# A change to a kernel

A Trainium2 kernel in raw Bass. Each change is traced through the code before it is run; then its result is given, and at the end why.

## The inputs

From the reference program:

~~~python
D_MODEL = 1024
BATCH = 1
SEQ = 128
DEPTH = 2
DEC_BATCH = 1
DEC_SEQ = 512
PAST_LEN = 128
GRID_W = 64
N_EVEN = (DEPTH + 1) // 2
N_ODD = DEPTH // 2
HA_HEADS = 4
HA_DK = 128
HA_DV = 128
HA_W = HA_HEADS * HA_DK
CHUNK = 32
MLA_HEADS = 8
MLA_DN = 64
MLA_DR = 32
MLA_DV = 64
MLA_Q_RANK = 384
MLA_KV_RANK = 256
ROPE_BASE = 10000.0
Q_BLOCK = 128
AB_IN = 5 * HA_W + MLA_Q_RANK + MLA_KV_RANK + MLA_DR
AB_OUT = HA_HEADS * HA_DV + MLA_HEADS * MLA_DV
AB_SPLITS = (HA_W, 2 * HA_W, 3 * HA_W, 4 * HA_W, 5 * HA_W, 5 * HA_W + MLA_Q_RANK, 5 * HA_W + MLA_Q_RANK + MLA_KV_RANK)
SC_W = 512
SC_K = 3
CF_W = 512
CF_K = 31
CD_IN = 3 * SC_W + 2 * CF_W
CD_OUT = SC_W + CF_W
CD_SPLITS = (SC_W, 2 * SC_W, 3 * SC_W, 3 * SC_W + CF_W)
N_GROUPS = 4
EXP_PER_GROUP = 8
N_EXPERTS = N_GROUPS * EXP_PER_GROUP
EXP_FF = 128
TOP_K = 2
ALPHA = (2.0 * DEPTH) ** 0.25
BETA = (8.0 * DEPTH) ** -0.25
LN_EPS = 1e-5
RMS_EPS = 1e-6
F32 = jnp.float32
~~~

The reference program's inputs, by name, type and shape:

~~~text
x_prompt: float32 [1, 128, 1024]
x_sample: float32 [1, 512, 1024]
state_hgrn_fwd: float32 [1, 1, 4, 128, 128]
state_hgrn_bwd: float32 [1, 1, 4, 128, 128]
cache_mla_ckv: float32 [1, 1, 128, 256]
cache_mla_krope: float32 [1, 1, 128, 32]
c: float32 [1, 1024]
c_ctx: float32 [1024]
mod_w: float32 [2, 1024, 6144]
mod_b: float32 [2, 6144]
ln_g: float32 [2, 2, 1024]
ln_b: float32 [2, 2, 1024]
ab_w_in: float32 [1, 1024, 3232]
ab_w_out: float32 [1, 1024, 1024]
hgrn_lb_logits: float32 [2, 2, 512]
hgrn_norm_g: float32 [1, 128]
mla_q_norm_g: float32 [1, 384]
mla_w_uq: float32 [1, 384, 768]
mla_kv_norm_g: float32 [1, 256]
mla_w_ukv: float32 [1, 256, 1024]
cd_w_in: float32 [1, 1024, 2560]
cd_w_out: float32 [1, 1024, 1024]
sc_conv_w: float32 [1, 3, 512]
cf_conv_w: float32 [1, 31, 512]
cf_conv_b: float32 [1, 512]
cf_ln_g: float32 [1, 512]
cf_ln_b: float32 [1, 512]
moe_w_group: float32 [2, 1024, 4]
moe_w_expert: float32 [2, 1024, 32]
moe_w_gate: float32 [2, 32, 1024, 128]
moe_w_up: float32 [2, 32, 1024, 128]
moe_w_down: float32 [2, 32, 128, 1024]
~~~

## The kernel

This version passes the check below. Parts that the changes do not touch are left out, as marked.

~~~python
import concourse.bass as bass
from concourse import mybir
from contextlib import ExitStack
import numpy as np
D = 1024
KD = D // 128
NT = 5
NLAT = 512
NTOK = 640
CH = 32
HA, DK = 4, 128
MH, DN, DR, DV = 8, 64, 32, 64
QR, KVR = 384, 256
AB_IN = 5 * 512 + QR + KVR + DR
NE, NG, EG, FF = 32, 4, 8, 128
# ... lines 16 to 24 left out
NEXTRA = 4 * (((2 * NTOK) // (SL + 1) + 3) // 4)
# ... lines 26 to 28 left out
CONST_COLS = [("ident", 128), ("sel", 2), ("pidx", 1), ("mask_f", 128), ("mask_b", 128), ("tri", 128), ("ones", 192),
              ("iota", 128), ("reset", 160), ("perm", 128), ("cos", 512), ("sin", 512),
              ("first_slot", 32), ("extra_slot", 32), ("block_part", 32),
              ("pair_id", NCOL), ("iota_h", 128), ("scan_g", 20), ("scan_t", 160), ("quads", NEXTRA // 4)]
# ... lines 33 to 38 left out
NCONST = _at
def constants():
# ... lines 41 to 46 left out
    put("ident", slice(None), np.eye(128))
# ... lines 48 to 50 left out
    put("ones", slice(None), 1.0)
# ... lines 52 to 75 left out
    put("quads", slice(None), 4 * np.arange(NEXTRA // 4)[None, :])
# ... lines 77 to 81 left out
MOD_STEP = {5 * p + t: 4 * p + i for p in range(4) for i, t in enumerate((0, 1, 2, 4)) if p or t}
# ... lines 83 to 91 left out
def fill_groups():
    names = []
    for step in FILL_AT:
        for piece in step[0] + step[1]:
            name = piece[:-1] if piece[0] in ("fb", "fbc") else piece
            if name not in names:
                names.append(name)
    return {name: n for n, name in enumerate(names)}
CD_ORDER = (3, 4, 1, 2, 0)
CD_BEHIND = {(0, 1): [("mean",)], (0, 2): [("var", 0), ("var", 1)]}
TAP_ROUNDS = (7, 4, 2)
# ... lines 103 to 110 stand in the diff
        if l == 0:
            g += [(kind, 0, c) for kind, c in FIRST_MODS]
        if l == 0:
            g.append(("xT", 0, 0))
            for t in range(NT):
                g.append(("cq", t))
                if t == 0:
                    g.append(("xT", 0, 1))
                if t + 2 < NT:
                    g.append(("xT", 0, t + 2))
                g.append(("nT", t - 1 if t else NT))
                if t:
                    g.append(("v", t - 2 if t > 1 else 4))
# ... lines 124 to 129 left out
            for n, (p, t) in enumerate(steps):
                if n + 1 < len(steps):
                    g += both("s", *steps[n + 1])
                if n in KEY_STEP:
                    g.append(("kN", KEY_STEP[n]))
                if n in QUERY_STEP:
                    g.append(("qN", QUERY_STEP[n]))
                if n in (4, 5):
                    g.append(("qR" if n == 4 else "qP", 1))
                g += both("pt", p, t)
                if n in MOD_STEP:
                    g.append(("mod",) + ATTN_MODS[MOD_STEP[n]])
                if n - 1 in MOD_STEP and mod_result(*ATTN_MODS[MOD_STEP[n - 1]]):
                    g.append(mod_result(*ATTN_MODS[MOD_STEP[n - 1]]))
            for c in range(2):
                for j in range(4):
                    g.append(("hq", c, j))
                    if (c, j) == (0, 0):
                        g.append(("o", 3, 4))
                    if (c, j) in PROJ_MODS:
                        g.append(("mod",) + PROJ_MODS[c, j])
# ... lines 151 to 155 left out
                    g += [("cd", c, j)] + CD_BEHIND.get((c, j), [])
        for kind, t in OUT_ORDER:
            if kind != "oaT":
                g.append((kind, l, t))
# ... lines 160 to 167 stand in the diff
    ACT = mybir.ActivationFunctionType
    AX = mybir.AxisListType
    GROUP = psum_groups()
    FILL = fill_groups()
    ctx = ExitStack()
    with ctx:
        def sb(name, shape, dt=f32):
            return ctx.enter_context(nc.sbuf_tensor(name, shape, dt))
        def sem(name):
            return ctx.enter_context(nc.semaphore(name))
        C = sb("consts", [128, NCONST])
# ... lines 179 to 182 left out
        GR = sb("gate_rows", [128, 2048])
# ... lines 184 to 215 left out
        RI = sb("extra_pairs", [128, 1], i32)
        IXG = sb("gather_now", [128, 2], i32)
        IXY = sb("scatter_now", [128, 2], i32)
        PS = ctx.enter_context(nc.psum_tensor("ps", [128, 4, 1024], f32))
        def const(name, rows=slice(0, 128)):
            a, b = COFF[name]
            return C[rows, a:b]
        ident = const("ident")
# ... lines 224 to 226 left out
        YD = nc.dram_tensor("expert_rows", [2 * NTOK, D], f32).ap()
        slot_full = [sem(f"slot_full{i}") for i in range(4)]
        slot_free = [sem(f"slot_free{i}") for i in range(4)]
# ... lines 230 to 246 left out
        fill_full, fill_free = sem("fill_full"), sem("fill_free")
# ... lines 248 to 254 left out
        rt_hot, d_lnb, wr_folded, rows_ready = sem("rt_hot"), sem("d_lnb"), sem("wr_folded"), sem("rows_ready")
# ... lines 256 to 265 left out
        def moe_sems(l):
            names = ["xw0", "xw1", "xwd0", "xwd1", "g0", "g1", "t", "xa", "xv", "gu", "sg", "hid", "ht", "hc",
                     "down", "ya", "yv", "s0", "s1", "s_ix", "pool_passed", "x_slot"]
# ... lines 269 to 271 left out
        pair_down = [sem(f"pair_down{i}") for i in range(4)]
        gathered = [sem(f"gathered{i}") for i in (2, 3)]
        d_r5 = sem("d_r5")
        z_ready, y_half = sem("z_ready"), sem("y_half")
# ... lines 276 to 303 stand in the diff
            return bank(b)
        def pair_bank(u):
            return bank(2 + u % 2)
        def result_bank(u, half):
            return bank(4 + 2 * (u % 2) + half)
        def at_least(eng, which, value):
            if not isinstance(value, int) or value > 0:
                eng.wait_ge(which, value)
# ... lines 312 to 392 left out
        GATE_ROW, NORM_ROWS = GR[0:1, :], GR[32:33, :]
# ... lines 394 to 417 left out
        WITEM["rows",] = {"last": ("xT", 0, NT - 1)}
        def item(name, s, last, parts):
            words_in[s] += 16 * len(parts)
            WITEM[name] = {"slot": s, "value": words_in[s], "parts": parts, "last": last, "before": in_slot[s]}
            in_slot[s] = name
            items.append(name)
# ... lines 424 to 441 left out
        for a, (l, c) in enumerate(ATTN_MODS):
# ... lines 443 to 458 left out
        for n, c in enumerate(CD_ORDER):
# ... lines 460 to 466 left out
        def weights(pe, *name):
            it = WITEM[name]
            pe.wait_ge(w_full[it["slot"]], it["value"])
            return slot3(it["slot"])
        NP0 = NE // 2
# ... lines 472 to 483 left out
        def _(sp):
            sp.dma_start(C[:, 0:NFIRST], A["consts"][:, 0:NFIRST]).then_inc(d_const, 16)
# ... lines 486 to 493 left out
            def load_parts(l):
                for i in range(2):
                    sp.wait_ge(d_mr[i], 64 * (4 * l + 4))
                at_least(sp, d_mod, MOD_DMAS * l)
# ... lines 498 to 512 left out
            def load_item(n):
# ... lines 514 to 516 left out
                for dst, src in it["parts"]:
                    sp.dma_start(dst, src).then_inc(w_full[it["slot"]], 16)
# ... lines 519 to 532 left out
            for l in range(2):
                m = MS[l]
                lo, hi = (0, N_ITEMS0) if l == 0 else (N_ITEMS0, len(items))
                for n in range(lo, hi):
# ... lines 537 to 552 left out
                    if n == 5:
                        sp.dma_start(X[:, 1:4, :], xs[:, 1:4, :]).then_inc(d_x[1], 16)
                        sp.dma_start(X[:, 4, :], A["x_prompt"][0]).then_inc(d_x[1], 16)
                        sp.dma_start(C[:, NFIRST:NCONST], A["consts"][:, NFIRST:NCONST]).then_inc(d_const_b, 16)
                    if items[n] == ("wo", 1, 0):
                        load_folds(1)
                    if n == N_ITEMS0 + 2:
                        sp.wait_ge(d_mod, MOD_DMAS * 2)
                        emptied(sp, "gate", 0, 1)
# ... lines 562 to 567 left out
                if l == 0:
# ... lines 569 to 572 left out
                    sp.wait_ge(fill_full, len(FILL))
# ... lines 574 to 579 left out
                for u in range(NP0):
# ... lines 581 to 583 left out
                    at_least(sp, m["down"], u - 3)
# ... lines 585 to 588 left out
                quads = sp.value_load(RI[0:1, 0:1], min_val=0, max_val=NEXTRA // 4)
                with sp.If(quads > 0):
                    with sp.Fori(0, quads) as j:
# ... lines 592 to 606 left out
        def _(pool):
# ... lines 608 to 649 left out
            for l in range(2):
# ... lines 651 to 683 left out
                def second_norm_rows():
                    pool.wait_ge(x_ready, 10 * l + 5)
                    filled(pool, "xT", 1, 2)
                    pool.dma_start(LNR[:, 0, :], A["ln_g"][l, 1].partition_broadcast(128)).then_inc(d_lnb, 16)
                    pool.dma_start(LNR[:, 1, :], A["ln_b"][l, 1].partition_broadcast(128)).then_inc(d_lnb, 16)
# ... lines 689 to 697 left out
                pool.dma_start(GATE_ROW, MODD[l, 3:4].rearrange("i g c -> i (g c)")).then_inc(d_r5, 16)
                if l:
                    pool.dma_start(NORM_ROWS[:, 0:1024], A["ln_g"][l, 1:2, :]).then_inc(d_lnb, 16)
                    pool.dma_start(NORM_ROWS[:, 1024:2048], A["ln_b"][l, 1:2, :]).then_inc(d_lnb, 16)
                for u in range(NP0):
# ... lines 703 to 707 left out
                    if u < NP0 - 2:
                        gather(u % 4, TIY[:, 0, u + 4:u + 5])
                    pool.wait_ge(m["ya"], u + 1)
                    pool.wait_ge(m["yv"], u + 1)
                    if u in (NP0 - 4, NP0 - 3):
                        pool.sem_inc(m["x_slot"], 1)
                    at_least(pool, m[f"s{par}"], 16 * (u // 2))
                    scatter(par, TIY[:, 1, u:u + 1])
                pool.wait_ge(rt_ready, l + 1)
                quads = pool.value_load(RI[0:1, 0:1], min_val=0, max_val=NEXTRA // 4)
                with pool.If(quads > 0):
                    with pool.Fori(0, quads) as j:
                        for u in range(2):
                            pool.wait_ge(m["t"], j * 2 + (NP0 + u + 1))
                            pool.wait_ge(m[f"g{u}"], j * 16 + 4 * NP0 + 16)
                            pool.sem_inc(m["pool_passed"], 1)
                            column(IXG[:, u:u + 1], 0, j * 2 + (NP0 + u + 2), j * 4 + (2 * u + 1))
                            gather(u, IXG[:, u:u + 1])
                            pool.wait_ge(m[f"s{u}"], j * 16 + 8 * NP0)
                            pool.sem_inc(m["pool_passed"], 1)
                            column(IXY[:, u:u + 1], 1, j * 2 + (NP0 + u), j * 4 + (2 * u + 2))
                            pool.wait_ge(m["ya"], j * 2 + (NP0 + u + 1))
                            pool.wait_ge(m["yv"], j * 2 + (NP0 + u + 1))
                            pool.sem_inc(m["x_slot"], 1)
                            scatter(u, IXY[:, u:u + 1])
                pool.wait_ge(m["s0"], quads * 16 + 8 * NP0)
                pool.wait_ge(m["s1"], quads * 16 + 8 * NP0)
                pool.wait_ge(m["g0"], quads * 16 + (4 * NP0 + 16))
                pool.wait_ge(m["g1"], quads * 16 + (4 * NP0 + 16))
                pool.sem_inc(moe_done, 1)
                if l == 0:
                    second_norm_rows()
                    pool.wait_ge(d_lnb, 32)
                    filled(pool, "xT", 1, 4)
# ... lines 742 to 747 left out
        def _(act):
# ... lines 749 to 754 left out
            def h_evac0(t):
                g = 0 if t < 4 else 1
                filled(act, "xT", 0, t)
                for k in range(4):
                    ins = A_(HT[:, k, t * 128:t * 128 + 128], ps("xT", 0, t)[:, k * 128:k * 128 + 128], ACT.Identity,
                             bias=MC[:, 0, 0, k, g:g + 1], scale=MC[:, 0, 1, k, g:g + 1])
                release(ins, "xT", 0, t)
# ... lines 762 to 779 left out
            for i, (a, b) in enumerate(((0, 1), (0, 0), (1, 0))):
# ... lines 781 to 790 left out
                    ins = A_(HT[:, k, t * 128:t * 128 + 128], ps("xT", 1, t)[:, k * 128:k * 128 + 128], ACT.Identity,
                             bias=MC[:, 1, 0, k, g:g + 1], scale=MC[:, 1, 1, k, g:g + 1])
# ... lines 793 to 898 left out
            def turned_keys(i):
# ... lines 900 to 902 left out
                A_(KTT[:, i % 2, :], bank(1)[:, 0:256], ACT.Copy).then_inc(h_turned, 1)
# ... lines 904 to 934 left out
            for i in range(20):
# ... lines 936 to 943 left out
                if d == 0:
                    t = n
                    act.wait_ge(ho_full, i + 1)
                    A_(HO[:, t, 256 * hp:256 * hp + 256], bank(2)[:, 0:256], ACT.Copy).then_inc(ho_free, 1)
# ... lines 948 to 965 left out
            for l in range(2):
                m = MS[l]
                if l == 1:
# ... lines 969 to 995 left out
                    for c in CD_ORDER:
                        f = ACT.Sigmoid if c == 4 else ACT.Copy
                        for j in range(4):
# ... lines 999 to 1011 left out
                            elif c == 2:
                                release(A_(SQ[:, j, 0:640], src[:, 0:640], f), "cd", c, j)
                            elif c == 4:
# ... lines 1015 to 1038 left out
                def turned(n0, u):
                    act.wait_ge(m["t"], n0 + (u + 1))
                    at_least(act, m["gu"], n0 + (u - 1))
                    A_(XGT[:, u % 2, 0:512], turned_bank(0), ACT.Copy).then_inc(m["xa"], 1)
                def pairs(n0, s0, count):
                    turned(n0, 0)
                    for u in range(count):
                        act.wait_ge(m["gu"], n0 + (u + 1))
                        at_least(act, m["hid"], n0 + (u - 1))
# ... lines 1048 to 1051 left out
                        at_least(act, m[f"s{u % 2}"], s0 + 16 * (u // 2))
                        A_(ZT[:, u % 2, 0:512], result_bank(u, 0), ACT.Copy).then_inc(m["ya"], 1)
                emptied(act, "tb", l)
                pairs(0, 0, NP0)
                act.wait_ge(rt_ready, l + 1)
                quads = act.value_load(RI[0:1, 0:1], min_val=0, max_val=NEXTRA // 4)
                with act.If(quads > 0):
                    with act.Fori(0, quads) as j:
                        pairs(j * 2 + NP0, j * 16 + 8 * NP0, 2)
# ... lines 1061 to 1064 left out
                broadcast("gate", R5)
                if l:
                    broadcast("norm", LNR)
# ... lines 1068 to 1082 left out
        def _(dve):
# ... lines 1084 to 1118 left out
            def h_evac0(t):
                g = 0 if t < 4 else 1
                filled(dve, "xT", 0, t)
                for k in range(4, KD):
                    ins = V.tensor_scalar(HT[:, k, t * 128:t * 128 + 128], ps("xT", 0, t)[:, k * 128:k * 128 + 128],
# ... lines 1124 to 1151 left out
            for k in range(2):
                for t in range(NT):
                    ins = V.tensor_scalar(PAY[:, k, t:t + 1], const("pidx"), 128.0 * t + k * NTOK + 1.0, None, ALU.add)
# ... lines 1155 to 1176 left out
            cosr, sinr = const("cos"), const("sin")
# ... lines 1178 to 1271 left out
            def out_add(i):
# ... lines 1273 to 1277 left out
                V.tensor_tensor(dst, bank(2)[:, 0:256], dst, ALU.add).then_inc(ho_free, 1)
# ... lines 1279 to 1303 left out
            for i in range(20):
# ... lines 1305 to 1307 left out
                mask = const("mask_f" if d == 0 else "mask_b").bitcast(i32).unsqueeze(1).to_broadcast([128, 2, 128])
# ... lines 1309 to 1311 left out
                V.copy_predicated(SC[:, d, i % 2, :, :], mask,
                                  bank(0)[:, 0:256].rearrange("p (h t) -> p h t", h=2)).then_inc(h_masked, 1)
# ... lines 1314 to 1316 left out
                for step in range(4):
                    j = step if d == 0 else 3 - step
                    for hh in range(2):
                        at = 20 * hh + t * 4 + j
                        nxt = ST[:, i % 2, hh, step, :] if step < 3 else CAR[:, i % 3, hh, :]
                        ins = V.scalar_tensor_tensor(out=nxt, in0=state_before(i, n, step, hh), scalar=HE[:, u % 2, at:at + 1],
                                                     in1=bank(4 + j)[:, hh * 128:hh * 128 + 128], op0=ALU.mult, op1=ALU.add)
                        if step == 3 and hh == 1:
                            ins.then_inc(h_state, 1)
                        elif hh == 1:
# ... lines 1327 to 1333 left out
                if u < 3:
                    if n == 0:
                        chunk_sums(u + 1)
                    elif n == 1:
                        decay_arguments(u + 1)
                    elif n == 2:
                        decayed_rows(u + 1)
                    elif n == 3:
                        carried_rows(u + 1)
                elif n >= 2:
# ... lines 1344 to 1365 left out
            def gated_convolutions():
# ... lines 1367 to 1369 left out
                def gate(j):
# ... lines 1371 to 1391 left out
                for j in range(4):
                    gate(j)
# ... lines 1394 to 1437 left out
            for l in range(2):
# ... lines 1439 to 1448 left out
                    dve.wait_ge(cd_out, 8)
                def expert_rows(t):
                    b, g = t % 2, (0 if t < 4 else 1)
                    if t >= 2:
# ... lines 1453 to 1458 stand in the diff
                    dve.wait_ge(ln_shift, 10 * l + t + 1)
                    filled(dve, "lg", l, t)
                    release(V.scalar_tensor_tensor(out=LG[:, t, :], in0=ps("lg", l, t)[:, 0:36], scalar=RSD[:, t, 1:2],
                                                   in1=LGADD[:, 0, g, :], op0=ALU.mult, op1=ALU.add), "lg", l, t)
# ... lines 1463 to 1465 left out
                def fold_router():
# ... lines 1467 to 1477 left out
                    for i, dst in enumerate((WRX, WBX)):
# ... lines 1479 to 1482 left out
                    for i, src in enumerate((WBX, WRX)):
# ... lines 1484 to 1491 left out
                def choose(t0, n):
# ... lines 1493 to 1495 left out
                    first_best(LG[:, ts, 0:4], n, 4, const("scan_g")[:, 0:4 * n], gm[:, ts], of(2, 4), of(2, 4, 20),
# ... lines 1497 to 1503 left out
                    reset32 = const("reset")[:, 0:32 * n]
# ... lines 1505 to 1507 left out
                for t in range(NT):
# ... lines 1509 to 1513 left out
                    if t < 4:
# ... lines 1515 to 1528 left out
                        expert_rows(t)
                        if t == 0:
                            fold_router()
                    else:
# ... lines 1533 to 1543 left out
                            dve.wait_ge(z_ready, 6 * l + t + half + 1)
                            chain(V.bn_stats(ST6[:, b, half, :], ZT[:, b, w]))
                            if half == 0:
                                logits(2)
                                choose(0, 3)
# ... lines 1549 to 1554 stand in the diff
                def by_tile(a):
                    return a.rearrange("p (t e) -> p t e", t=NT)
                def by_expert(a):
                    return a.rearrange("p (e t) -> p t e", t=NT)
                chain(V.tensor_tensor(by_expert(TAKEN), by_tile(RT[:, 3, :]), by_tile(RT[:, 4, :]), ALU.add))
                V.tensor_tensor_scan(UPTO, const("scan_t"), TAKEN, 0.0, ALU.mult, ALU.add).then_inc(rt_mask, 1)
                H4 = HOT.rearrange("p i s -> p (i s)")[:, 0:320].rearrange("p (k t e) -> p k t e", k=2, t=NT)
                M4 = RT[:, 3:5, :].rearrange("p k (t e) -> p k t e", t=NT)
                H3 = H4.rearrange("p k t e -> p (k t) e")
# ... lines 1564 to 1570 stand in the diff
                chain(V.tensor_reduce(BASE, H3, AX.X, ALU.add))
                filled(dve, "ct", l)
                rank, total = ps("ct", l)[:, 0:160], ps("ct", l)[:, 512:544]
                chain(V.tensor_scalar(NXM[:, 0:32], total, 1.0 / SL, MAGIC, ALU.mult, ALU.add))
                chain(V.tensor_scalar(NXB[:, 1:33], NXM[:, 0:32], -MAGIC, 0.0, ALU.add, ALU.max))
                chain(V.tensor_tensor_scan(XE[:, 0:32], const("ones")[:, 0:32], NXB[:, 0:32], 0.0, ALU.mult, ALU.add))
                chain(V.scalar_tensor_tensor(out=XB[:, 0:32], in0=XE[:, 0:32], scalar=float(SL), in1=const("extra_slot"), op0=ALU.mult, op1=ALU.add))
# ... lines 1578 to 1589 left out
                chain(V.tensor_tensor(PAIR, SLOTM.unsqueeze(2).to_broadcast([128, 2 * NT, NCOL]),
                                      const("pair_id").unsqueeze(1).to_broadcast([128, 2 * NT, NCOL]), ALU.is_equal))
                PAY10 = PAY[:, :, :].rearrange("p k t -> p (k t)")
                for i in range(2 * NT):
                    V.tensor_scalar(HOT[:, i, :], const("iota_h"), INPAIR[:, i:i + 1], PAY10[:, i:i + 1], ALU.is_equal,
# ... lines 1595 to 1605 left out
                def extra_blocks():
                    chain(V.tensor_tensor(XI[:, 0:32], XE[:, 0:32], NXB[:, 1:33], ALU.add))
                    chain(V.tensor_tensor(RS[:, 8, 0:NEXTRA // 4], XI[:, 31:32].to_broadcast([128, NEXTRA // 4]), const("quads"), ALU.is_gt))
                    chain(V.tensor_reduce(RS[:, 7, 0:1], RS[:, 8, 0:NEXTRA // 4], AX.X, ALU.add))
                    chain(V.tensor_copy(RI[:, :], RS[:, 7, 0:1]))
                    chain(V.tensor_tensor(EXW, XI[:, 0:32].unsqueeze(1).to_broadcast([128, NEXTRA, NE]),
                                          const("iota")[:, 0:NEXTRA].unsqueeze(2).to_broadcast([128, NEXTRA, NE]), ALU.is_le))
                    chain(V.tensor_reduce(EXF, EXW, AX.X, ALU.add))
                    V.tensor_scalar(EXI[:, :], EXF, float(NE - 1), None, ALU.min).then_inc(rt_ready, 1)
                def weights_of_pairs():
# ... lines 1616 to 1621 left out
                    for k in range(2):
                        for t in range(NT):
                            V.tensor_scalar(pair_diagonal(k * NT + t), ident, W12[:, k, t:t + 1], None, ALU.mult).then_inc(pair_diag, 1)
                def turned(n0, u):
                    dve.wait_ge(m["t"], n0 + (u + 1))
                    at_least(dve, m["gu"], n0 + (u - 1))
                    V.tensor_copy(XGT[:, u % 2, 512:1024], turned_bank(1)).then_inc(m["xv"], 1)
                def pairs(n0, s0, count):
                    turned(n0, 0)
                    for u in range(count):
                        dve.wait_ge(m["sg"], n0 + (u + 1))
                        at_least(dve, m["ht"], n0 + (u - 1))
                        V.tensor_tensor(HID[:, u % 2, :], pair_bank(u)[:, 128:256], SG[:, u % 2, :], ALU.mult).then_inc(m["hid"], 1)
                        dve.wait_ge(m["ht"], n0 + (u + 1))
                        at_least(dve, m["down"], n0 + (u - 1))
# ... lines 1637 to 1640 left out
                        at_least(dve, m[f"s{u % 2}"], s0 + 16 * (u // 2))
                        V.tensor_copy(ZT[:, u % 2, 512:1024], result_bank(u, 1)).then_inc(m["yv"], 1)
                        if count == NP0 and u == 2:
                            extra_blocks()
                        if count == NP0 and u == 4:
                            weights_of_pairs()
                pairs(0, 0, NP0)
                dve.wait_ge(rt_ready, l + 1)
                quads = dve.value_load(RI[0:1, 0:1], min_val=0, max_val=NEXTRA // 4)
                with dve.If(quads > 0):
                    with dve.Fori(0, quads) as j:
                        pairs(j * 2 + NP0, j * 16 + 8 * NP0, 2)
# ... lines 1653 to 1663 left out
                emptied(dve, "gate", l, 1)
                def mixed_rows(t, done):
                    q, g = 10 * l + 5 + t, (0 if t < 4 else 1)
                    b = q % 2
                    filled(dve, "ys", l, t)
                    release(V.tensor_tensor(ZT[:, b, :], ps("ys", l, t), R5[:, g, :], ALU.mult), "ys", l, t)
                    emptied(dve, "ys", l, t)
                    return V.scalar_tensor_tensor(out=ZT[:, b, :], in0=X[:, t, :], scalar=ALPHA, in1=ZT[:, b, :],
                                                  op0=ALU.mult, op1=ALU.add, accum_out=done)
                def final_rows(t):
# ... lines 1674 to 1676 left out
                    emptied(dve, "norm", 1, 1)
# ... lines 1678 to 1682 left out
                if l == 0:
# ... lines 1684 to 1691 left out
                    filled(dve, "xT", 1, 4)
                    for k in range(4, KD):
                        ins = V.tensor_scalar(HT[:, k, 512:640], ps("xT", 1, 4)[:, k * 128:k * 128 + 128],
# ... lines 1695 to 1705 left out
        def _(pe):
            T = nc.tensor
            def mod_product(l, c):
                weights(pe, "mod", l, c)
                open_group(pe, "mod", l, c)
                w = slot3(WITEM[("mod", l, c)]["slot"])[:, 0:4096].rearrange("p (k n) -> p k n", k=8)
# ... lines 1712 to 1716 left out
            def mod_turn(l, c):
                emptied(pe, "mod", l, c)
                open_group(pe, "modb", l, c)
                for b in range(4):
                    ins = T.matmul(ps("modb", l, c)[:, 2 * b:2 * b + 2], MR[:, c % 2, b * 128:b * 128 + 128],
                                   const("sel"), start=True, stop=True)
# ... lines 1723 to 1725 left out
            def x_turn0(t):
                pe.wait_ge(d_x[0 if t == 0 else 1], 16 if t == 0 else 32)
                at_least(pe, h_half, t if t > 1 else 0)
                open_group(pe, "xT", 0, t)
                for k in range(KD):
                    ins = T.transpose(ps("xT", 0, t)[:, k * 128:k * 128 + 128], X[:, t, k * 128:k * 128 + 128], ident)
                close_group(ins, "xT", 0, t)
            def turn_normed(t):
                if t < NT:
                    pe.wait_ge(norm_ready, t + 1)
                    at_least(pe, cq_turned, t)
# ... lines 1737 to 1741 left out
                if t < NT:
                    for r in range(3):
                        T.transpose(ps("nT", t)[:, r * 128:r * 128 + 128], src[:, r * 128:r * 128 + 128], ident)
                rows = CQ[:, t, QR:672] if t < NT else CC
                for r in range(2):
                    T.transpose(ps("nT", t)[:, 512 + r * 128:640 + r * 128], rows[:, r * 128:r * 128 + 128], ident)
                for j in range(4):
                    ins = T.matmul(ps("nT", t)[32 * j:32 * j + 32, 768:896], rows[:, KVR:288], ident, start=True, stop=True)
                close_group(ins, "nT", t)
            def mixed_sum(l, t):
                pe.wait_ge(d_y[t], 32 * (l + 1))
                open_group(pe, "ys", l, t)
                for k in range(2):
                    for b in range(2):
                        c = slice(512 * b, 512 * b + 512)
                        ins = T.matmul(ps("ys", l, t)[:, c], pair_diagonal(k * NT + t), YB[k][:, t, c],
                                       start=(k == 0), stop=(k == 1))
                close_group(ins, "ys", l, t)
            def x_turn1(t):
                pe.wait_ge(ln_normed, NT + t + 1)
                open_group(pe, "xT", 1, t)
                for k in range(KD):
                    ins = T.transpose(ps("xT", 1, t)[:, k * 128:k * 128 + 128], X[:, t, k * 128:k * 128 + 128], ident)
                close_group(ins, "xT", 1, t)
            def broadcast_row(kind, l, h, ones, row):
                open_group(pe, kind, l, h)
                for b in range(2):
                    at = 1024 * h + 512 * b
                    ins = T.matmul(ps(kind, l, h)[:, 512 * b:512 * b + 512], ones, row[:, at:at + 512], start=True, stop=True)
                close_group(ins, kind, l, h)
# ... lines 1772 to 1785 stand in the diff
                open_group(pe, *name)
                for a, b in ((0, 512), (512, 640)):
                    if b == 640 and name[0] == "cd":
                        emptied(pe, "xT", 1, 4)
# ... lines 1790 to 1819 left out
            T.matmul(v[:, 192:288], V1[:, :], C[0:96, 0:96], start=True, stop=True)
            T.matmul(v[:, 16:60], V2[:, :], C[0:44, 0:44], start=True, stop=True)
            close_group(T.matmul(v[:, 64:188], V3[:, :], C[0:124, 0:124], start=True, stop=True), "vec")
# ... lines 1823 to 1826 left out
            wa, wb = w8(weights(pe, "cqa")), w8(slot3(WITEM[("cqb",)]["slot"]), AB_IN - 3072)
            uq = slot3(WITEM[("uq",)]["slot"])[:, 0:2304].rearrange("p (k n) -> p k n", k=3)
            ukv = slot3(WITEM[("ukv",)]["slot"])[:, 1280:3328].rearrange("p (k n) -> p k n", k=2)
# ... lines 1830 to 1842 left out
            for t in range(NT):
                emptied(pe, "xT", 0, t)
# ... lines 1845 to 1854 left out
            perm = const("perm")
# ... lines 1856 to 1872 left out
            def query_columns(name, heads, columns):
                n = 128 // len(heads)
                open_group(pe, *name)
                for a, b in ((0, 512), (512, 640)):
                    for r in range(3):
                        for i, h in enumerate(heads):
# ... lines 1879 to 1911 left out
            def weighted_values(n, out):
# ... lines 1913 to 1916 left out
                for j, kb in enumerate(blocks):
# ... lines 1918 to 1922 left out
            def turn_weights(n):
                p, t = divmod(n, NT)
                for i in range(2):
# ... lines 1926 to 1931 left out
                    for j in range(len(key_blocks(t))):
                        ins = T.transpose(ps("pt", h, t)[:, j * 128:j * 128 + 128], PB[n % 2][i][:, j * 128:j * 128 + 128], ident)
# ... lines 1934 to 1976 left out
            def scores_keys(i):
# ... lines 1978 to 1984 left out
                at_least(pe, h_masked, i)
                for hh in range(2):
                    ins = T.matmul(bank(0)[:, hh * 128:hh * 128 + 128], k[:, hh, tc], q[:, hh, tc], start=True, stop=True)
                ins.then_inc(hs_full, 1)
                at_least(pe, h_turned, i)
                for hh in range(2):
                    ins = T.transpose(bank(1)[:, hh * 128:hh * 128 + 128], k[:, hh, tc], ident)
                ins.then_inc(hk_full, 1)
            def chunk_products(i):
# ... lines 1994 to 1997 left out
                at_least(pe, h_state, i)
                for hh in range(2):
                    h = 2 * hp + hh
                    for j in range(4):
                        r = slice(32 * j, 32 * j + 32)
                        ins = T.matmul(bank(4 + j)[:, hh * 128:hh * 128 + 128], KTT[r, i % 2, hh * 128:hh * 128 + 128],
                                       HV[r, t, h * 128:h * 128 + 128], start=True, stop=True)
                ins.then_inc(hd_full, 1)
            def mixed_outputs(i):
# ... lines 2007 to 2013 left out
                at_least(pe, ho_free, i)
                o, q = bank(2), by_head(q_tilde(u))
# ... lines 2016 to 2025 left out
            def filler(piece):
                kind = piece[0]
                if kind == "fb":
# ... lines 2029 to 2032 left out
                    for k in range(4 * part, 4 * part + 4):
                        ins = T.matmul(bank(3), w[:, k, j * 128:j * 128 + 128], HT[:, k, 0:512], start=(k == 0), stop=(k == KD - 1))
                    if part:
                        close_group(ins, "fb", j)
                elif kind == "fbc":
# ... lines 2038 to 2041 left out
                    for j in (2 * part, 2 * part + 1):
                        for k in range(KD):
                            ins = T.matmul(bank(3)[:, j * 128:j * 128 + 128], w[:, k, j * 128:j * 128 + 128], HT[:, k, 512:640],
# ... lines 2045 to 2047 left out
                else:
# ... lines 2049 to 2051 left out
                    for k in range(KD):
                        ins = T.matmul(bank(3)[:, 0:256], HT[:, k, t * 128:t * 128 + 128], w[:, k, 256 * half:256 * half + 256],
# ... lines 2054 to 2071 left out
            pe.wait_ge(fill_free, len(FILL))
            def gated_turn(t):
                pe.wait_ge(o_ready, 4 - t if t < 4 else 5)
                open_group(pe, "oaT", t)
                for j in range(4):
                    ins = T.transpose(ps("oaT", t)[:, j * 128:j * 128 + 128], HO[:, t, j * 128:j * 128 + 128], ident)
# ... lines 2078 to 2080 left out
            for l in range(2):
                m = MS[l]
                if l == 1:
                    for t in range(4):
                        emptied(pe, "xT", 1, t)
                    def column_sums(name, src, b):
                        return [T.matmul(ps(*name)[:, (b * 512 if name[0] == "mean" else 0):(b * 512 if name[0] == "mean" else 0) + 328],
                                         const("ones")[:, 0:128], src[:, j, b * 328:b * 328 + 328], start=(j == 0), stop=(j == 3))
# ... lines 2089 to 2104 left out
                def turn_rows(t):
                    open_group(pe, "hT", l, t)
                    for k in range(KD):
                        if k == 0 or (k == 4 and t == 4):
                            pe.wait_ge(z_ready, 6 * l + t + 1 + k // 4)
                        ins = T.transpose(ps("hT", l, t)[:, k * 128:k * 128 + 128], ZT[:, t % 2, k * 128:k * 128 + 128], ident)
# ... lines 2111 to 2122 left out
                for kind, t in OUT_ORDER:
                    if (kind, t) in IN_LAST_TILE:
                        continue
# ... lines 2126 to 2128 left out
                    elif kind == "y":
                        if l == 0:
                            emptied(pe, "oaT", t)
                        if l == 1 and t == 0:
                            first_out(w0, w1)
                            continue
# ... lines 2135 to 2137 left out
                    elif kind == "ab":
                        pe.wait_ge(d_mod, MOD_DMAS * 2 + 64 * (l + 1))
                        open_group(pe, "ab", l, t)
                        close_group(T.matmul(ps("ab", l, t)[:, 0:32], MR[0:32, 0, 0:128], C[0:32, 0:32], start=True, stop=True),
                                    "ab", l, t)
                    elif kind == "bias":
                        pe.wait_ge(wr_folded, 6 * (l + 1))
                        open_group(pe, "bias", l, t)
                        ins = T.matmul(ps("bias", l, t)[:, 0:144], const("ones")[:, 0:128], FOLDED.rearrange("p i g n -> p (i g n)"),
                                       start=True, stop=True)
                        close_group(ins, "bias", l, t)
                    elif kind == "hT":
# ... lines 2150 to 2152 left out
                def keep_clock(i, count):
                    name = ("clock", l, i)
                    open_group(pe, *name)
                    for k in range(count):
                        ins = T.matmul(ps(*name)[:, 0:512], ident, C[:, 0:512], start=True, stop=True)
                        if k == count - 2:
                            close_group(ins, *name)
                    release(ins, *name)
                keep_clock(0, 3)
                open_group(pe, "ct", l)
                T.matmul(ps("ct", l)[:, 512:544], const("ones")[:, 0:128], const("block_part"), start=True, stop=False)
                pe.wait_ge(rt_mask, l + 1)
                T.matmul(ps("ct", l)[:, 512:544], const("ones")[:, 0:128], RT[:, 5, :].rearrange("p (e t) -> p e t", t=NT)[:, :, NT - 1],
# ... lines 2166 to 2179 stand in the diff
                for t in range(1, NT):
                    emptied(pe, "lg", l, t)
                emptied(pe, "ct", l)
                emptied(pe, "tb", l)
                def turn(n0, u, b, landed, value):
                    pe.wait_ge(landed, value)
                    at_least(pe, m["xa"], n0 + u)
                    at_least(pe, m["xv"], n0 + u)
                    rows = XG[b].rearrange("s (p k) -> s k p", k=KD)
                    for k in range(KD):
                        ins = T.transpose(turned_bank(k // 4)[:, (k % 4) * 128:(k % 4) * 128 + 128], rows[:, k, :], ident)
                    ins.then_inc(m["t"], 1)
                def gate_up(n0, u, at_pair):
                    pe.wait_ge(m["xa"], n0 + (u + 1))
                    pe.wait_ge(m["xv"], n0 + (u + 1))
                    at_least(pe, m["hc"], n0 + (u - 1))
# ... lines 2196 to 2202 left out
                def turn_hidden(n0, u):
                    pe.wait_ge(m["hid"], n0 + (u + 1))
                    T.transpose(pair_bank(u)[:, 256:384], HID[:, u % 2, :], ident).then_inc(m["ht"], 1)
                def down(n0, u, at_pair):
                    pe.wait_ge(m["hc"], n0 + (u + 1))
                    at_least(pe, m["ya"], n0 + (u - 1))
                    at_least(pe, m["yv"], n0 + (u - 1))
# ... lines 2210 to 2221 left out
                for u in range(NP0):
# ... lines 2223 to 2225 left out
                    if u + 1 < NP0:
# ... lines 2227 to 2231 left out
                quads = pe.value_load(RI[0:1, 0:1], min_val=0, max_val=NEXTRA // 4)
                with pe.If(quads > 0):
                    with pe.Fori(0, quads) as j:
                        n0 = j * 2 + NP0
                        def slot_of_extra(u):
                            return u
                        def extra_turn(u):
                            turn(n0, u, u, m[f"g{u}"], j * 16 + (4 * NP0 + 16))
                        extra_turn(0)
                        for u in range(2):
                            pe.wait_ge(m[f"xw{u}"], j * 64 + 64)
                            gate_up(n0, u, slot_of_extra)
                            if u == 0:
                                extra_turn(1)
# ... lines 2246 to 2251 stand in the diff
_INS = ['x_prompt', 'x_sample', 'state_hgrn_fwd', 'state_hgrn_bwd', 'cache_mla_ckv', 'cache_mla_krope', 'c', 'c_ctx',
        'mod_w', 'mod_b', 'ln_g', 'ln_b', 'ab_w_in', 'ab_w_out', 'hgrn_lb_logits', 'hgrn_norm_g', 'mla_q_norm_g',
        'mla_w_uq', 'mla_kv_norm_g', 'mla_w_ukv', 'cd_w_in', 'cd_w_out', 'sc_conv_w', 'cf_conv_w', 'cf_conv_b',
        'cf_ln_g', 'cf_ln_b', 'moe_w_group', 'moe_w_expert', 'moe_w_gate', 'moe_w_up', 'moe_w_down']
# ... lines 2256 to 2272 left out
~~~

## The check

Each version is built for the chip and then run in the instruction-level simulator with its race detector on. The run must end, and the outputs must be finite and agree with the reference within bounds. A version can fail by a data race, a semaphore race, a deadlock, NaN or inf, wrong values, a read of memory that it has not written, or a refusal by the build. The simulator fills memory that was never written with NaN and refuses most reads of bytes that still belong to an earlier tile.

## Change 1, to the kernel above

~~~diff
--- before.py
+++ after.py
@@ -103,8 +103,8 @@
 OUT_ORDER = [("y", 0), ("oaT", 4), ("ab", 0), ("y", 1), ("hT", 0), ("y", 2), ("bias", 0), ("hT", 1), ("lg", 0), ("y", 3), ("hT", 2), ("lg", 1),
              ("y", 4), ("hT", 3), ("lg", 2), ("lg", 3), ("hT", 4), ("lg", 4)]
 IN_LAST_TILE = [("hT", 3), ("lg", 2)]
-COMBINE_ORDER = [[("gate", 0), ("gate", 1), ("ys", 0), ("ys", 1), ("ys", 2), ("xT", 0), ("ys", 3), ("xT", 1), ("ys", 4), ("xT", 2), ("xT", 3), ("xT", 4)],
-                 [("gate", 0), ("gate", 1), ("ys", 0), ("norm", 0), ("norm", 1)] + [("ys", t) for t in range(1, NT)]]
+COMBINE_ORDER = [[("slot", 0), ("gate", 0), ("gate", 1), ("ys", 0), ("ys", 1), ("ys", 2), ("xT", 0), ("ys", 3), ("xT", 1), ("ys", 4), ("xT", 2), ("xT", 3), ("xT", 4)],
+                 [("slot", 0), ("gate", 0), ("gate", 1), ("norm", 0), ("norm", 1)] + [("ys", t) for t in range(NT)]]
 def psum_groups():
     g = [("vec",)]
     for l in range(2):
@@ -160,8 +160,17 @@
             elif l == 0:
                 g.append((kind, t))
         g += [("clock", l, 0), ("ct", l), ("clock", l, 1), ("tb", l), ("clock", l, 2)]
-        g += [(kind, 1 if kind == "xT" else l, t) for kind, t in COMBINE_ORDER[l]]
-    return {name: n for n, name in enumerate(g)}
+        for kind, t in COMBINE_ORDER[l]:
+            g.append((kind, t) if kind == "slot" else (kind, 1 if kind == "xT" else l, t))
+    where, used, slot = {}, [0] * 4, 0
+    for name in g:
+        if name[0] == "slot":
+            slot = name[1]
+            continue
+        where[name] = (slot, used[slot])
+        used[slot] += 1
+        slot = (slot + 1) % 4
+    return where
 def build(nc, A, O):
     f32, i32, bf16 = mybir.dt.float32, mybir.dt.int32, mybir.dt.bfloat16
     ALU = mybir.AluOpType
@@ -276,28 +285,27 @@
         def ps(*name):
             if name in FILL:
                 return bank(3)
-            return PS[:, GROUP[name] % 4, :]
+            return PS[:, GROUP[name][0], :]
         def open_group(pe, *name):
             if name in FILL:
                 at_least(pe, fill_free, FILL[name])
                 return
-            n = GROUP[name]
-            if n >= 4:
-                pe.wait_ge(slot_free[n % 4], n // 4)
+            slot, uses = GROUP[name]
+            at_least(pe, slot_free[slot], uses)
         def close_group(ins, *name):
-            ins.then_inc(fill_full if name in FILL else slot_full[GROUP[name] % 4], 1)
+            ins.then_inc(fill_full if name in FILL else slot_full[GROUP[name][0]], 1)
         def filled(eng, *name):
             if name in FILL:
                 eng.wait_ge(fill_full, FILL[name] + 1)
             else:
-                eng.wait_ge(slot_full[GROUP[name] % 4], GROUP[name] // 4 + 1)
+                eng.wait_ge(slot_full[GROUP[name][0]], GROUP[name][1] + 1)
         def release(ins, *name):
-            ins.then_inc(fill_free if name in FILL else slot_free[GROUP[name] % 4], 1)
+            ins.then_inc(fill_free if name in FILL else slot_free[GROUP[name][0]], 1)
         def emptied(eng, *name):
             if name in FILL:
                 eng.wait_ge(fill_free, FILL[name] + 1)
             else:
-                eng.wait_ge(slot_free[GROUP[name] % 4], GROUP[name] // 4 + 1)
+                eng.wait_ge(slot_free[GROUP[name][0]], GROUP[name][1] + 1)
         def bank(b):
             return PS[:, b // 2, (b % 2) * 512:(b % 2) * 512 + 512]
         def turned_bank(b):
@@ -1453,6 +1461,10 @@
                         dve.wait_ge(d_hst[b], 16 * ((3 if b == 0 else 2) * l + (t - 2) // 2 + 1))
                     dve.wait_ge(ln_normed, 10 * l + t + 1)
                     chain(V.tensor_tensor(HB[:, b, :], X[:, t, :], R4[:, g, :], ALU.mult))
+                    if t < 4:
+                        shifted_rows(t)
+                def shifted_rows(t):
+                    b, g = t % 2, (0 if t < 4 else 1)
                     V.tensor_tensor(HB[:, b, :], HB[:, b, :], R3[:, g, :], ALU.add).then_inc(h_ready, 1)
                 def logits(t):
                     g = 0 if t < 4 else 1
@@ -1549,6 +1561,7 @@
                         V.bn_aggr(MV[:, b, :], ST6[:, b, :, :]).then_inc(ln_var, 1)
                         scale_shift(q)
                 logits(3)
+                expert_rows(4)
                 logits(4)
                 choose(3, 2)
                 TAKEN, UPTO = RT[:, 0, :], RT[:, 5, :]
@@ -1564,7 +1577,7 @@
                 D4 = GROUP_GAP.rearrange("p (t g) -> p t g", t=NT)
                 V.tensor_tensor(D4, gl, gm.unsqueeze(2).to_broadcast([128, NT, 4]), ALU.subtract).then_inc(rt_exp_in, 1)
                 V.tensor_tensor(ex, m2, m1, ALU.subtract).then_inc(rt_exp_in, 1)
-                expert_rows(4)
+                shifted_rows(4)
                 V.memset(NXB[:, 0:1], 0.0)
                 chain(V.tensor_tensor(H4.rearrange("p k t e -> p (k t) e"), M4.rearrange("p k t e -> p (k t) e"),
                                       const("first_slot").unsqueeze(1).to_broadcast([128, 2 * NT, NE]), ALU.mult))
@@ -1772,14 +1785,10 @@
             def combine(l):
                 pe.wait_ge(pair_diag, 2 * NT * (l + 1))
                 for kind, t in COMBINE_ORDER[l]:
+                    if kind == "slot" or kind in ("gate", "norm"):
+                        continue
                     if kind == "ys":
                         mixed_sum(l, t)
-                    elif kind == "gate":
-                        pe.wait_ge(d_r5, 16 * (l + 1))
-                        broadcast_row(kind, l, t, const("ones")[0:1, 0:128], GATE_ROW)
-                    elif kind == "norm":
-                        pe.wait_ge(d_lnb, 64)
-                        broadcast_row(kind, l, t, const("ones")[32:33, 0:128], NORM_ROWS)
                     else:
                         x_turn1(t)
             def project_cm(name, w, col):
@@ -2166,14 +2175,14 @@
                          start=False, stop=True)
                 T.matmul(ps("ct", l)[:, 0:160], const("ones")[:, 0:128], RT[:, 5, :], start=True, stop=False)
                 close_group(T.matmul(ps("ct", l)[:, 0:160], const("tri"), RT[:, 0, :], start=False, stop=True), "ct", l)
-                keep_clock(1, 4)
+                keep_clock(1, 8)
                 open_group(pe, "tb", l)
                 for i in range(2 * NT):
                     pe.wait_ge(rt_hot, 2 * NT * l + i + 1)
                     ins = T.matmul(ps("tb", l)[:, 0:NCOL], HOT[:, i, :], PAIR[:, i, :],
                                    start=(i == 0), stop=(i == 2 * NT - 1))
                 close_group(ins, "tb", l)
-                keep_clock(2, 5)
+                keep_clock(2, 7)
                 emptied(pe, "hT", l, 4)
                 for i in range(3):
                     emptied(pe, "clock", l, i)
@@ -2246,6 +2255,17 @@
                             turn_hidden(n0, u)
                             pe.wait_ge(m[f"xwd{u}"], j * 32 + 32)
                             down(n0, u, slot_of_extra)
+                pe.wait_ge(d_r5, 16 * (l + 1))
+                for h in range(2):
+                    broadcast_row("gate", l, h, const("ones")[0:1, 0:128], GATE_ROW)
+                if l:
+                    pe.wait_ge(d_lnb, 64)
+                    pe.wait_ge(m["ya"], quads * 2 + NP0)
+                    pe.wait_ge(m["yv"], quads * 2 + NP0)
+                    for h in range(2):
+                        broadcast_row("norm", l, h, const("ones")[32:33, 0:128], NORM_ROWS)
+                for k in range(3 if l else 7):
+                    T.matmul(bank(0) if k % 2 else bank(1), ident, C[:, 0:512], start=True, stop=True)
                 pe.wait_ge(moe_done, l + 1)
                 combine(l)
     return nc
~~~

### Trace

1. The hunks, in order.
 - `COMBINE_ORDER`: adds `("slot", 0)` markers, and for l = 1 moves both norm groups ahead of `ys 0`.
 - `psum_groups`: returns a (slot, uses) pair with a count per slot. A marker resets the next slot.
 - `ps`, `open_group`, `close_group`, `filled`, `release`, `emptied`: use that pair with `slot_full` and `slot_free`.
 - `expert_rows`: the add of R3 into HB becomes `shifted_rows`, called inside only for t < 4.
 - DVE: `expert_rows(4)` moves before `logits(4)`, and `shifted_rows(4)` stands at the old place.
 - `combine`: skips slot, gate and norm.
 - `keep_clock`: counts go from 4 to 8 and from 5 to 7.
 - PE after the expert loop: gate broadcasts, norm broadcasts for l = 1, then 7 (l = 0) or 3 (l = 1) matmuls into `bank(0)`/`bank(1)`, before the `moe_done` wait.

2. Slot numbering. `where[name] = (slot, used[slot])`, then the slot advances mod 4.
 - l = 0: the marker gives gate 0 slot 0, gate 1 slot 1, ys 0 slot 2, ys 1 slot 3, ys 2 slot 0, xT 0 slot 1, ys 3 slot 2, xT 1 slot 3, ys 4 slot 0, xT 2 slot 1, xT 3 slot 2, xT 4 slot 3. The next group after it is in slot 0.
 - l = 1: gate 0 and 1 take slots 0 and 1, norm 0 and 1 take slots 2 and 3, ys 0 takes slot 0, and ys 4 takes slot 0 again.
 - Can a skipped slot break the wait values? The first use of a slot has uses 0, and `at_least` skips a wait for 0. A group with uses u waits for `slot_free[slot]` to reach u, and reads wait for `slot_full` at uses + 1. Each slot counts only its own groups, so a jump leaves no gap. PE opens them in this order: gate, norm, then the ys/xT list. The count closes.

3. `keep_clock(1, 8)` and `keep_clock(2, 7)`. The close sits at `k == count - 2` (6 and 5) and the release on the last matmul. One increment of each semaphore is made whatever the count, and the group is emptied before the expert phase by `emptied(pe, "clock", l, i)`. Only time is added.

4. `expert_rows(4)` on DVE. b = 0 and t = 4, so it waits `d_hst[0]` at 16·(3l + 2) for l = 0 or l = 1, which covers the store of tile 2, the previous holder of HB[0]. It then waits `ln_normed` at 10l + 5 and multiplies into HB[:, 0, :] through `chain`. `shifted_rows(4)` later adds R3 with g = 1 in place and increments `h_ready` once, so the store still starts after the add. Does the earlier wait for `ln_normed` close a cycle? The engine that increments it, and what that engine waits for before, are in left-out lines. The visible `scale_shift(q)` for the tile stands before the call, so no cycle is shown.

5. Gate broadcasts against the expert banks. `bank(b)` is `PS[:, b // 2, (b % 2) * 512 ...]`, so slot 0 is banks 0 and 1, slot 1 banks 2 and 3. Could the last pair still be reading them?
 - Banks 0 and 1 are the turned banks. `gate_up` for the last pair waits `xa` and `xv`, which follow the ACT and DVE copies out of them.
 - Banks 2 and 3 are pair banks. `down` waits `m["hc"]` for that pair, and `hc` comes behind `ht`, which comes behind `hid`. The gate and up halves are read before that.
 Both are on PE's queue ahead of the broadcasts, so the old readers have finished. `d_r5` at 16·(l + 1) orders GATE_ROW, which Pool issues before its pair loop.

6. Norm broadcasts, l = 1. Slots 2 and 3 are banks 4 to 7, the result banks. The added waits on `ya` and `yv` at quads·2 + NP0 cover all of ACT's and DVE's result copies. `quads` comes from PE's own `value_load`, before the `If`. `d_lnb` at 64 is 32 from layer 0 and 32 from NORM_ROWS. Ordered.

7. The dummy matmuls: `T.matmul(bank(0) if k % 2 else bank(1), ident, C[:, 0:512], start=True, stop=True)`. Operands are legal: f32 output of 512 columns, one bank each. For l = 0, k = 0 writes bank 1, k = 1 bank 0, k = 2 bank 1, and so on to k = 6 on bank 1. For l = 1, banks 1, 0, 1.
 Who holds banks 0 and 1 at that moment? By step 2, gate 0 is slot 0, which is exactly those two banks. `broadcast_row("gate", l, 0, ...)` has just written them and `close_group` has raised `slot_full[0]`.

8. Who reads gate 0, and does anything hold the dummies back until then? ACT runs `broadcast("gate", R5)` after its pairs; DVE needs it through `emptied(dve, "gate", l, 1)` before `mixed_rows` multiplies by R5. The body of `broadcast` is left out, but it is the consumer of the group that fills R5.
 Between the gate broadcasts and the dummies PE has, for l = 0, no wait except `open_group` for gate 1, which waits on `slot_free[1]` for earlier groups. It does not wait for `slot_free[0]` after gate 0. For l = 1 the waits on `d_lnb`, `ya`, `yv` and the opens of slots 2 and 3 also say nothing about gate 0's release. The next wait on slot 0 is the open of ys 2 (l = 0) or ys 0 (l = 1), after the dummies.
 So ACT's read of banks 0 and 1 starts from `slot_full[0]`, while PE writes those same banks freely. Nothing orders the two.

9. Consequence on the machine. At l = 0 ACT may still be copying the last result half when PE finishes gate 0, so the dummies can overwrite gate 0 before the read, or overlap it. The Trainium skill's PSUM page states that a TensorE write and a ScalarE read on one bank and quadrant at once raise a collision and that the reader gets wrong data. If they land first, R5's first group holds constants from `C[:, 0:512]`, which would be wrong values too, but the unordered pair exists on every schedule.

10. Weighing. The slot counts, the norm banks and the clock counts close; the `ln_normed` order rests on unseen lines and shows no cycle. The unordered write of banks 0 and 1 over the live gate 0 is present in both layers, with no semaphore between it and ACT's read. The forecast is that the race detector reports PE against ACT on PSUM banks 0 and 1 in layer 0, before values are compared.

Verdict before the run: it fails with a data race (chance of passing: 5 in 100).

### Result

The version failed with a data race.

~~~text
PsumBankConflict: PSUM bank conflict (core 0): Activation READ(ps) and the earlier PE WRITE(ps) both use PSUM bank 0, partitions 0-31, and nothing orders them: the earlier instruction is PE instruction #2519 and engine Activation is only synchronized with PE instructions through #2511.
Prior Instruction I-8669 :  PE Matmult out=[dt.float32@ps_set:[[4096, 128], [1, 512]]] in=[dt.float32@consts_set:[[2584, 128], [1, 512]], dt.float32@consts_set:[[2584, 128], [1, 128]]] start_tensor_calc=True stop_tensor_calc=True tile_size=(128, 128) tile_position=(0, 0) 
Current Instruction I-2432 : ACT Activation wait:S[slot_full0]>=49 out=[dt.float32@scratch_set+4096:[[15360, 128], [1, 1024]]] in=[dt.float32@ps_set:[[4096, 128], [1, 1024]], 0, 1, 0] func=ActivationFunctionType.Copy  update:S[slot_free0]++1
~~~

## Trying a fix

Step 8 found this: the ACT read is the `gate` copy, waiting `slot_full0` >= 49 and so synchronized only through PE #2511, while PE #2519 is a dummy writing bank 0. The dummies can run before gate 0 is live; moving them ahead needs no extra wait.

~~~diff
--- before.py
+++ after.py
@@ -2256,4 +2256,6 @@
                             pe.wait_ge(m[f"xwd{u}"], j * 32 + 32)
                             down(n0, u, slot_of_extra)
+                for k in range(3 if l else 7):
+                    T.matmul(bank(0) if k % 2 else bank(1), ident, C[:, 0:512], start=True, stop=True)
                 pe.wait_ge(d_r5, 16 * (l + 1))
                 for h in range(2):
@@ -2265,6 +2267,4 @@
                     for h in range(2):
                         broadcast_row("norm", l, h, const("ones")[32:33, 0:128], NORM_ROWS)
-                for k in range(3 if l else 7):
-                    T.matmul(bank(0) if k % 2 else bank(1), ident, C[:, 0:512], start=True, stop=True)
                 pe.wait_ge(moe_done, l + 1)
                 combine(l)
~~~

Before the gates, banks 0 and 1 hold only turned rows, whose ACT and DVE copies the last `gate_up` awaited through `xa` and `xv`. Gate 0 then follows the dummies on PE's queue, and ACT's read is ordered after both by `slot_full0`. No semaphore count changes and no wait is added. The remaining risk is a hidden fault: ACT now fills R5 possibly before `moe_done`, and its surrounding waits are left out. Chance of passing: 86 in 100.

The patched version passed the check.

The patched version passed in the simulator and was not run on a chip. The patch cures the fault: all dummies in both layers stay, on banks 0 and 1, ahead of gate 0 and with no wait added. It gives up their place between the broadcasts and the `moe_done` wait. The run does not say when ACT fills R5; the forecast marks that as resting on left-out lines.

## Why change 1 failed

The Trainium skill's PSUM page gives the rule: a TensorE write and a ScalarE read on one bank and quadrant at once raise a collision, and the read returns wrong data. A write that lands first destroys gate 0. A chip would be harmed.

Before the change, the writes that `combine` made to gate 0's slot after gate 0 belonged to later groups, and `open_group` made each of those groups wait on that slot's `slot_free` for the release. The dummies belong to no group.

The trace in hindsight. The forecast was right. Steps 7 and 8 decided it, and both hold: slot 0 is banks 0 and 1, and no wait on `slot_free[0]` separates gate 0 from the dummies.

In step 5, "Both are on PE's queue ahead of the broadcasts" means the `xa`/`xv` waits in `gate_up`, for the turned banks, and the `hc` wait in `down`, for the pair banks. The patched version leans on the first of these for the dummies as well.

Step 4 rested on left-out lines for the incrementer of `ln_normed`; the patched version keeps that move, and it passed. Step 8 inferred ACT's reader from a left-out body of `broadcast`; the message supplies it. Slot numbering and clock counts are also kept in the patched version.

To carry over. When filler matmuls are added to keep PE busy, map their banks to slots and check that no other engine can still be reading or writing those banks and that no closed but unread group holds them. Issue them before such a group is written, once the banks' earlier readers are done, or put a wait on the group's release in between.
